# A change to a kernel

A Trainium2 kernel in raw Bass. Each change is traced through the code before it is run; then its result is given, and at the end why.

## The inputs

From the reference program:

~~~python
D_MODEL = 1024
BATCH = 1
SEQ = 256
DEPTH = 2
EPS = 1e-6
NEG_INF = -1e30
HEAD_DIM = 64
ATT_HEADS = 8
ATT_WIDTH = ATT_HEADS * HEAD_DIM
MOBA_BLOCK = 256
MOBA_TOPK = 3
MOBA_Q_CHUNK = 32
ROPE_THETA = 10000.0
CONV_WIDTH = 256
CONV_GROUPS = 4
CONV_KERNEL = 31
GLA_HEADS = 4
GLA_DK = 64
GLA_DV = 64
GLA_KWIDTH = GLA_HEADS * GLA_DK
GLA_VWIDTH = GLA_HEADS * GLA_DV
GLA_GATE_RANK = 16
GLA_TAU = 16.0
GLA_CHUNK = 64
MIX_WIDTH = ATT_WIDTH + CONV_WIDTH + GLA_VWIDTH
IN_WIDTH = 3 * ATT_WIDTH + 2 * CONV_WIDTH + 2 * GLA_KWIDTH + 2 * GLA_VWIDTH + GLA_GATE_RANK
D_FF = 2816
FFN_RES = 0.5
N_MOD = 9
DEPTH_2 = 4
N_MIXERS = 3
MEM_LEN = 256
DA_HEADS = 8
DA_QK_DIM = 64
DA_V_DIM = 2 * DA_QK_DIM
Q_BLOCK = 128
REL_BUCKETS = 32
REL_MAX_DIST = 128
HG_EXPAND = 128
HG_HEADS = D_MODEL // HG_EXPAND
HG_V_DIM = D_MODEL // HG_HEADS
HG_CHUNK = 64
SG_CHUNK = 128
SG_GROUPS = 8
SG_WIDTH = D_MODEL
SG_GROUP_DIM = SG_WIDTH // SG_GROUPS
CA_HEADS = 4
CA_HEAD_DIM = D_MODEL // CA_HEADS
def setup_inputs(seed=0):
    out = dict(first_inputs(seed))
    for name, value in second_inputs(seed + 1).items():
        if name != "x":
            out[name + "_2"] = value
    return out
def setup_inputs(seed=0):
    import zlib
    import numpy as np
    out = dict(_drawn_inputs(seed))
    spreads = {}
    factors = {'ffn1_norm': 2.807,
     'q_norm': 8.0,
     'k_norm': 8.0,
     'conv_b': 2.83,
     'conv_norm_g': 2.887,
     'conv_norm_b': 5.801,
     'gla_gate_b': 5.476,
     'gla_out_norm': 5.093,
     'ffn2_norm': 3.195,
     'norm_cross_2': 8.0,
     'norm_mem_2': 8.0,
     'norm_final_2': 2.819,
     'da_lk1_2': 3.573,
     'da_lk2_2': 6.297,
     'da_subln_2': 3.188,
     'hg_lower_bounds_2': 5.121,
     'hg_onorm_2': 6.033,
     'sg_vnorm_2': 8.0}
    for name, (base, spread) in spreads.items():
        noise = np.random.default_rng([zlib.crc32(name.encode()), seed]).standard_normal(out[name].shape)
        drawn = base * np.exp(spread * noise) if base else spread * noise
        out[name] = __import__('jax').numpy.asarray(drawn.astype(out[name].dtype))
    for name, factor in factors.items():
        out[name] = (out[name] * factor).astype(out[name].dtype)
    return out
~~~

## The kernel

This version passes the check below. Parts that the changes do not touch are left out, as marked.

~~~python
from contextlib import ExitStack
import numpy as np
import concourse.bass as bass
from concourse import mybir
F32 = mybir.dt.float32
F32R = mybir.dt.float32r
I32 = mybir.dt.int32
ALU = mybir.AluOpType
ACT = mybir.ActivationFunctionType
AX = mybir.AxisListType
P = 128
D = 1024
KT = D // P
S = 256
ST = S // P
DEPTH1 = 2
DEPTH2 = 4
DFF = 2816
STEPS = DFF // 256
HD = 64
EPS = 1e-6
NEG = -1e30
SLOTS = 4
UNIT = 2048
AHEAD = SLOTS - 1
N_MOD = 9
ADA_UNITS = N_MOD * D // 256
ADA_BUFS = 4
# ... lines 29 to 35 stand in the diff
                  ("level", 7 * 128), ("tril", 128), ("freq", 1), ("eps", 1), ("one", 1), ("bucket", 384)):
    CONST[_name] = (_at, _n)
    _at += _n
N_CONST = _at
N_RESIDENT = CONST["bucket"][0]
def shape_constants():
    c = np.zeros((P, N_CONST), np.float32)
    def put(name, a):
        at, n = CONST[name]
        c[:a.shape[0], at:at + n] = a
    i = np.arange(P)
    put("ident", np.eye(P))
    put("ones", np.ones((P, P)))
    put("block", (i[:, None] // HD == i[None, :] // HD).astype(np.float32))
    rope = np.zeros((P, P))
    for m in range(P):
        if m % HD < HD // 2:
            rope[m + HD // 2, m] = -1.0
        else:
            rope[m - HD // 2, m] = 1.0
    put("rope", rope)
    diagonal = np.where(i[None, :] <= i[:, None], 0.0, NEG)
    put("causal", np.concatenate([diagonal, np.zeros((P, P)), diagonal], 1))
    levels = []
    for n in range(7):
        m = 1 << n
        s, t = i[:, None], i[None, :]
        levels.append((s // (2 * m) == t // (2 * m)) & (s % (2 * m) < m) & (t % (2 * m) >= m))
    put("level", np.concatenate(levels, 1).astype(np.float32))
    put("tril", (i[None, :] <= i[:, None]).astype(np.float32))
    one_hot = np.zeros((BUCKETS + 1, 384), np.float32)
    exact = BUCKETS // 2
    for y in range(384):
        d = 255 - y
        if d < 0:
            one_hot[BUCKETS, y] = 1.0
            continue
        large = exact + int(np.float32(np.log(np.float32(max(d, exact)) / np.float32(exact)))
# ... lines 74 to 79 left out
    put("one", np.ones((P, 1)))
# ... lines 81 to 83 left out
    at = 0
# ... lines 85 to 95 left out
class Stage:
    def __init__(self, kind, i=None, gain=None, ready=None, bank=None, mod=None, source=None, free=None,
                 pos=None, reads=None, modnorm=None, units=None, src=None, name=None, l=None, mixer=None,
# ... lines 99 to 102 left out
        self.mod, self.source, self.free, self.pos = mod, source, free, pos
# ... lines 104 to 108 left out
class Unit:
    def __init__(self, pos, slot, use, read, what, cols=256, token_major=False, bank=True):
        self.pos, self.slot, self.use, self.read, self.bank = pos, slot, use, read, bank
        self.what, self.cols, self.token_major = what, cols, token_major
class Plan:
# ... lines 114 to 127 left out
    def columns(self, w, c0, n, what, token_major=False, cols=256, bank=True):
        view = w.rearrange("(k p) m -> p k m", p=P)
        return [self.unit(view[:, :, c0 + 256 * i:c0 + 256 * i + cols], KT * cols, (what, i), cols, token_major, bank)
                for i in range(n)]
    def ffn(self, w_in, w_out):
        self.slot = 0
        a_view = w_in.rearrange("(k p) m -> p k m", p=P)
        st = Stage(kind="ffn", uses=list(self.uses), reads=list(self.reads), pos=len(self.stream))
# ... lines 136 to 142 left out
        ab(0)
        self.slot = 2
        self.slot = 0
        for j in range(1, STEPS):
            ab(j)
            out(j - 1)
        self.slot = 2
        out(STEPS - 1)
        self.slot = 0
        return st
def build(nc, a, out):
    ctx = ExitStack()
    with ctx:
        def sb(name, shape, dt=F32):
            return ctx.enter_context(nc.sbuf_tensor(name, shape, dt))
        def sem(name):
            return ctx.enter_context(nc.semaphore(name))
        raw = sb("raw", [P, SLOTS, UNIT])
        whi = sb("whi", [P, SLOTS, UNIT], F32R)
        wlo = sb("wlo", [P, SLOTS, UNIT], F32R)
        x = sb("x", [P, KT, S])
        hhi = sb("hhi", [P, KT, S], F32R)
        hlo = sb("hlo", [P, KT, S], F32R)
        mhi = sb("mhi", [P, KT, S], F32R)
        mlo = sb("mlo", [P, KT, S], F32R)
        ghi = sb("ghi", [P, 2, S], F32R)
        glo = sb("glo", [P, 2, S], F32R)
        con = sb("con", [P, N_RESIDENT])
        vec = sb("vec", [P, 4, P])
        mods = sb("mods", [P, 2 * N_MOD * KT])
        gain = sb("gain", [P, KT])
        scale_out = sb("scale_out", [P, KT])
        silu_c = sb("silu_c", [P, KT])
        taps = sb("taps", [P, DEPTH1, 2, CONV_K])
        rstd = sb("rstd", [P, 2, S])
        cs = sb("cs", [P, 2, S])
        gate_w = sb("gate_w", [P, DEPTH1, S])
# ... lines 180 to 186 stand in the diff
            at, n = CONST[name]
            return con[0:rows, at:at + n]
        ident, ones, block = const("ident"), const("ones"), const("block")
        eps = const("eps")
        def col(name, i=0, n=1):
            tile, at = ROWS[name]
            return vec[:, tile, at + i:at + i + n]
        def work(at, *dims):
            n = int(np.prod(dims))
            v = W[:, at:at + n]
            if len(dims) == 2:
                return v.rearrange("p (a b) -> p a b", a=dims[0])
            if len(dims) == 3:
                return v.rearrange("p (a b c) -> p a b c", a=dims[0], b=dims[1])
            return v
# ... lines 202 to 208 stand in the diff
        pos_i = raw[:, 3, 1408:1664].bitcast(I32)
        bias_rows, bias_cols = raw[:, 3, 1664:1696], raw[:, 3, 1696:1704]
        bias_vec = raw[:, 3, 1664:2048]
        angle, turns, turned_sin, turned_cos = (raw[:, 2, 256 * n:256 * (n + 1)] for n in range(4))
        bias_line = raw[:, 2, 1024:1408]
        lb = raw[:, 2, 1408:1536].rearrange("p (n c) -> p n c", n=16)
        lam_in = raw[:, 2, 1536:2048].rearrange("p (n c) -> p n c", n=4)
        mq, mk, mv = work(0, 4, S), work(1024, 4, S), work(2048, ST, 512)
        m_s, m_pt = work(3072, 2, 384), work(3840, 2, 384)
        conv_h, conv_acc = work(3072, 2, S + CONV_K - 1), work(3072 + 2 * (S + CONV_K - 1), 2, S)
        m_sq, m_rs = work(4608, 512), work(5120, 512)
        m_t, m_rope = work(5632, 2, 512), work(6656, 512)
        c_q, c_k, c_f = work(7168, 2, S), work(7680, 2, S), work(8192, 2, S)
        c_v, c_r = work(8704, ST, S), work(9216, 2, S)
        c_A = work(9728, 4, 3 * P)
        gate_min, gate_abs, conv_sq = work(9728, 2, S), work(10240, 2, S), work(10752, 512)
        conv_y = work(11264, 2, S)
        c_g, conv_sig = conv_sq[:, 0:256], conv_y
        dq, dk, dv = work(0, KT, S), work(2048, KT, S), work(4096, ST, D)
        d_bias, d_s, d_pt = work(6144, 8, S), work(8192, 2, 2, 384), work(9728, 2, 384)
        d_sq, d_rs = work(10496, 512), work(11008, 512)
        hq, hk, hf, hv = work(0, KT, S), work(2048, KT, S), work(4096, KT, S), work(6144, ST, D)
        h_A = work(8192, 8, 3 * P)
        h_sq, h_rs, h_gate = work(4096, 512), work(4608, 512), work(2048, KT, S)
        su, sv = work(0, KT, S), work(2048, ST, D)
        s_wT, s_bias, s_w, s_t = work(4096, 8, P), work(5120, 8, P), work(6144, 8, P), work(7168, 2, 512)
        s_junk = work(8192, D)
        xk, xv, xq = work(2048, KT, S), work(4096, ST, D), work(6144, KT, S)
        x_p, x_pt = work(8192, 2, 512), work(9216, 2, 512)
        landed = [sem(f"unit_landed{i}") for i in range(SLOTS)]
        hi_done = [sem(f"unit_hi{i}") for i in range(SLOTS)]
        lo_done = [sem(f"unit_lo{i}") for i in range(SLOTS)]
        used = [sem(f"unit_used{i}") for i in range(SLOTS)]
        read = [sem(f"bank_read{i}") for i in range(SLOTS)]
        q = {n: sem(n) for n in (
            "const_in mem_in token_in rows_in misc_in bias_out aux_in "
            "rows_turned misc_turned bias_mm vec_copied tok_turned tok_copied pro_v pro_s c_ready "
            "ada_sum ada_red ada_col "
# ... lines 247 to 253 left out
        ada_landed = [sem(f"ada_landed{i}") for i in range(ADA_BUFS)]
# ... lines 255 to 259 left out
        PRO = Lane("pro_v", "vec cols line pos ang sin_a sin_b sin_c sin_d sin_e sin_f sin cos_a cos_b cos_c "
# ... lines 261 to 271 left out
        def norm(name, i, ready, bank, mod=None, source=None):
            st = Stage(kind="norm", i=take("norm"), gain=(name, KT * i), ready=ready, bank=bank, mod=mod,
                       source=source, free=last_use[0], pos=len(plan.stream), reads=list(plan.reads),
# ... lines 275 to 333 left out
                stages[-1].free = [(q["level_cp"], LEVELS * tree + 8)]
                stages.append(Stage(kind="hgrn_out", units=gate, last=gate[-1], tree=tree, gn=take("gn", 4)))
                w_out = a["hg_w_out_2"][j]
            else:
                w = a["sg_w_in_2"][j]
                units = project("sgu", plan.columns(w, 0, 4, "su") + plan.columns(w, D, 4, "sv", token_major=True))
                stages.append(Stage(kind="sgu", units=units, last=units[-1]))
                w_out = a["sg_w_out_2"][j]
            ready = out_project(w_out)
            wkv = a["ca_w_kv_2"][i]
            kunits = project("cross", plan.columns(wkv, 0, 4, "xk"), src="mem")
            norm("norm_cross_2", i, ready, 4)
            vunits = project("cross", plan.columns(wkv, D, 4, "xv", token_major=True), src="mem")
            qunits = project("cross", plan.columns(a["ca_w_q_2"][i], 0, 4, "xq"))
            stages.append(Stage(kind="cross", units=kunits + vunits + qunits, last=qunits[-1], heads=take("heads", 4),
                                pairs=take("pairs", 4)))
            ready = out_project(a["ca_w_o_2"][i])
            norm("norm_ffn_2", i, ready, 4)
            ready = ffn(a["ffn_w_gu_2"][i], a["ffn_w_down_2"][i])
        norm("norm_final_2", 0, ready, 2, source="final")
        stages.append(Stage(kind="final"))
        current = None
        for st in stages:
            if st.kind == "norm" and st.source is None:
                current = st.i
            st.h = current
        n_norms = sum(st.kind == "norm" for st in stages)
        n_stream = len(plan.stream)
        def all_read(units):
            need = {}
            for u in units:
                if u.bank:
                    need[u.slot] = u.read + 1
            return [(read[s], n) for s, n in need.items()]
        def bank_read(u):
            return read[u.slot], u.read + 1
        def product_of(u):
            return used[u.slot], u.use + 1
        def split_ahead(split):
            at = [0]
            last = {}
            def ahead(pos):
                while at[0] < n_stream and at[0] <= pos + AHEAD:
                    s, use, _, size = plan.stream[at[0]]
                    if last.get(s, -1) >= max(pos, 0):
                        return
                    split(s, use, size)
                    last[s] = at[0]
                    at[0] += 1
            return ahead
        def tiles4(v, cols, keep=slice(None)):
            return v.rearrange("p (c t) -> p c t", t=cols)[:, keep, :]
        def ffn_pos(st, j):
            base = st.pos + 2 + 4 * (j - 1)
            return (st.pos, st.pos + 1, None, None) if j == 0 else (base, base + 1, base + 2, base + 3)
        def Lane_conv_s(l, k):
            return q["conv_s"], 4 * l + k
        def tree_base(n):
            return n
        SG_V = SG_T = 4
        MIX_F = (0, 20)
        def mixer_done(st):
            m = st.mixer
            if m.kind == "mix1":
                return [(q["conv_lo"], m.l + 1), (q["values_lo"], m.pairs + 4),
                        (q["tree_lo"], tree_base(m.tree) + 1)]
            if m.kind == "hgrn_out":
                return [(q["tree_lo"], tree_base(m.tree) + 4)]
            if m.kind == "sgu":
                return [(q["sgu_lo"], 4)]
            return [(q["values_lo"], m.pairs + 4)]
        def rows2(v):
            return v.rearrange("p (a b) -> p a b", a=2)
        def level_parts(v, m):
            return v.rearrange("p k (b h m) -> p (k b) h m", h=2, m=m)
        UPS = 1 + 3 * 7 - 1
        block_ = ctx.enter_context(nc.Block())
        @block_.sync
        def _(sp):
            sent = [0]
            def load(semaphore, dst, src):
                sp.dma_start(dst, src).then_inc(semaphore, 16)
            def stream(upto):
                while sent[0] < min(upto, n_stream):
# ... lines 418 to 429 left out
                    else:
                        load(landed[s], dst.rearrange("p (k m) -> p k m", k=KT), src)
                    sent[0] += 1
            def ada(u):
                l, w = divmod(u, ADA_UNITS)
                if u >= ADA_BUFS:
                    sp.wait_ge(q["ada_sum"], 8 * (2 * ((u - ADA_BUFS) // 2) + 2))
                view = a["ada_w"][l].rearrange("(k p) m -> p k m", p=P)
                load(ada_landed[u % ADA_BUFS], ada_raw[:, u % ADA_BUFS], view[:, :, 256 * w:256 * (w + 1)])
# ... lines 439 to 443 left out
            for st in stages:
                if st.kind == "prologue":
# ... lines 446 to 467 left out
                    for u in range(ADA_BUFS):
# ... lines 469 to 471 left out
                    for u in range(ADA_BUFS, 8):
# ... lines 473 to 477 left out
                elif st.kind == "ffn":
                    stream(st.pos + 2)
                    if st.ada:
                        u, per = st.ada
                        stream(st.pos + 2 + 4)
                        if st.i:
                            sp.wait_ge(q["norm_lo"], 8 * (st.h + 1))
                        for j in range(STEPS - 1):
                            stream(st.pos + 2 + 4 * min(j + 1, STEPS - 1))
                            for n in range(per[j]):
                                ada(u + n)
                            u += per[j]
                    stream(st.pos + 2 + 4 * (STEPS - 1) + 2)
                elif st.kind in ("project", "mix1", "out"):
                    if st.kind == "project" and st.name == "diff":
                        d = next(t for t in stages if t.kind == "diff" and t.units is st.units)
                        sp.wait_ge(q["ffn_lo"], STEPS * (3 + d.layer) + 1)
# ... lines 495 to 498 left out
                    if st.kind == "project" and st.name == "sgu":
                        sp.wait_ge(q["ffn_lo"], STEPS * 5 + 1)
                        load(q["aux_in"], s_w, a["sg_w_s_2"][0].rearrange("g t s -> t g s"))
                        load(q["aux_in"], s_bias, a["sg_b_s_2"][0].partition_broadcast(P))
                    stream(st.units[-1].pos + 1)
# ... lines 504 to 510 left out
        def _(pool):
            nc.gpsimd.memset(gate_w[96:128, :, :], 0.0).then_inc(q["pro_s"], 1)
            for s, use, _, size in plan.stream:
                if s in LO_ON_DVE:
# ... lines 515 to 521 left out
        def _(act):
# ... lines 523 to 528 left out
            ahead = split_ahead(round_hi)
            def prologue(st):
# ... lines 531 to 534 left out
                f(silu_c[:, :], col("c", 0, KT), ACT.Silu).then_inc(q["c_ready"], 1)
# ... lines 536 to 543 left out
            def start(st):
# ... lines 545 to 549 left out
                ahead(-1)
            def norm(st):
                i = st.i
                if i:
                    ahead(st.pos)
# ... lines 555 to 568 left out
                for k in range(KT):
# ... lines 570 to 576 left out
            def ffn(st):
                for j in range(STEPS):
                    pa, pb, o0, o1 = ffn_pos(st, j)
                    ahead(pa)
# ... lines 581 to 584 left out
                    ahead(pb)
                    if j:
                        ahead(o1)
# ... lines 588 to 591 left out
                ahead(ffn_pos(st, STEPS)[3] - 2)
# ... lines 593 to 605 left out
            def take_out(u):
                ahead(u.pos)
# ... lines 608 to 634 left out
            def mix1(st):
                us = st.units
                GA = 4 * st.l
                for n, u in enumerate(us):
# ... lines 639 to 657 left out
                    if 7 <= n <= 10:
                        ahead(us[n + 1].pos)
# ... lines 660 to 772 left out
            def outp(st):
                for u in st.units:
                    ahead(u.pos)
# ... lines 776 to 787 left out
        def _(dve):
            v = nc.vector
            stt, tt, ts = v.scalar_tensor_tensor, v.tensor_tensor, v.tensor_scalar
            def take_lo(s, use, size):
                if s not in LO_ON_DVE:
# ... lines 793 to 798 left out
            ahead = split_ahead(take_lo)
# ... lines 800 to 802 left out
            def prologue(st):
# ... lines 804 to 814 left out
                pro("pos", v.tensor_copy(angle, pos_i))
# ... lines 816 to 818 left out
                t2 = float(np.float32(np.round((turn - t1) * 2 ** 22) / 2 ** 22))
                t3 = float(turn - t1 - t2)
                magic = 1.5 * 2 ** 23
                for name, dst, shift in (("sin", turned_sin, 0.0), ("cos", turned_cos, 0.25)):
                    pro(name + "_a", ts(turns, angle, 1.0 / turn, shift, ALU.mult, ALU.add))
                    pro(name + "_b", ts(turns, turns, magic, None, ALU.add))
                    pro(name + "_c", ts(turns, turns, magic, None, ALU.subtract))
                    pro(name + "_d", stt(dst, turns, -t1, angle, ALU.mult, ALU.add))
                    pro(name + "_e", stt(dst, turns, -t2, dst, ALU.mult, ALU.add))
                    pro(name + "_f", stt(dst, turns, -t3, dst, ALU.mult, ALU.add))
                    if shift:
                        pro(name + "_g", ts(dst, dst, turn / 4, None, ALU.add))
                    pro(name, ts(dst, dst, 3.1415925, -3.1415925, ALU.min, ALU.max))
                tt(lam_in[:, 0, :], lam_in[:, 0, :], lam_in[:, 1, :], ALU.mult)
                pro("lam_m", tt(lam_in[:, 2, :], lam_in[:, 2, :], lam_in[:, 3, :], ALU.mult))
                v.tensor_reduce(lam[:, 4:6], rows2(lam_in[:, 0, :]), AX.X, ALU.add)
                pro("lam_s", v.tensor_reduce(lam[:, 6:8], rows2(lam_in[:, 2, :]), AX.X, ALU.add))
                dve.wait_ge(q["c_ready"], 4)
                pro("lam_d", tt(lam[:, 0:2], lam[:, 10:12], lam[:, 8:10], ALU.subtract))
                for j in range(2):
                    m = ts(lam[:, j:j + 1], lam[:, j:j + 1], -LAM_INIT[j], None, ALU.add)
                pro("lam", m)
                for j in range(2):
                    ts(lam[:, 12 + j:13 + j], col("da_subln_2", j), 1.0 - LAM_INIT[j], None, ALU.mult)
                pro("cols_s", ts(lam[:, 14:16], col("q_norm", 0, 2), 0.125, None, ALU.mult))
                bounds = col("hg_lower_bounds_2", 0, 32).rearrange("p (n k) -> p n k", n=4)
                pro("mx_a", tt(lb[:, 0, :], bounds[:, 0, :], bounds[:, 1, :], ALU.max))
                pro("mx_b", tt(lb[:, 0, :], lb[:, 0, :], bounds[:, 2, :], ALU.max))
                pro("mx_c", tt(lb[:, 0, :], lb[:, 0, :], bounds[:, 3, :], ALU.max))
                pro("mx_d", tt(lb[:, 4:8, :], bounds, lb[:, 0:1, :].broadcast_to([P, 4, KT]), ALU.subtract))
                dve.wait_ge(q["c_ready"], 5)
                pro("sum_a", tt(lb[:, 12, :], lb[:, 8, :], lb[:, 9, :], ALU.add))
                pro("sum_b", tt(lb[:, 12, :], lb[:, 12, :], lb[:, 10, :], ALU.add))
                pro("sum_c", tt(lb[:, 12, :], lb[:, 12, :], lb[:, 11, :], ALU.add))
                pro("inv", v.reciprocal(lb[:, 13, :], lb[:, 12, :]))
                pro("e0", tt(lb[:, 14, :], lb[:, 8, :], lb[:, 13, :], ALU.mult))
                pro("e1", tt(lb[:, 15, :], lb[:, 9, :], lb[:, 13, :], ALU.mult))
# ... lines 856 to 869 stand in the diff
                            dve.wait_ge(q["ada_sum"], 8 * u + 2 * k + c - 1)
                            m = stt(acc, w, silu_c[:, k:k + 1], acc, ALU.mult, ALU.add)
                        m.then_inc(q["ada_sum"], 1)
            def ada_columns(u0, u1, batch):
                dve.wait_ge(q["ada_red"], u1)
                for l in range(DEPTH1):
                    a0, a1 = max(2 * u0, 72 * l), min(2 * u1, 72 * (l + 1))
                    if a0 < a1:
                        m = tt(mods[:, a0:a1], ps[:, 3, a0:a1], vec[:, 2 + l, a0 - 72 * l:a1 - 72 * l], ALU.add)
                m.then_inc(q["ada_col"], 1)
                dve.wait_ge(q["ada_col"], batch)
            def start(st):
# ... lines 882 to 888 stand in the diff
                i = st.i
                if i:
                    ahead(st.pos)
                name, at = st.gain
                if st.mod is not None:
                    l, n = st.mod
                    sc = 72 * l + 8 * (3 * n + 1)
                    dve.wait_ge(q["norm_t"], 8 * i)
                    stt(gain[:, :], mods[:, sc:sc + 8], 1.0, col(name, at, KT), ALU.add, ALU.mult)\
                        .then_inc(q["norm_gain"], 1)
                    dve.wait_ge(q["norm_gain"], st.modnorm + 1)
                dve.wait_ge(q["norm_rs"], i + 1)
                for k in range(KT):
                    g = gain[:, k:k + 1] if st.mod is not None else col(name, at + k)
                    stt(norm_x[:, k, :], x[:, k, :], g, rstd[:, 1, :], ALU.mult, ALU.mult).then_inc(q["norm_t"], 1)
                if st.source == "final":
                    return
                hi, lo = (mhi, mlo) if st.source == "mem" else (hhi, hlo)
                for k in range(KT):
                    shift = 0.0
                    if st.mod is not None:
                        c = 72 * l + 24 * n + k
                        shift = mods[:, c:c + 1]
                    dve.wait_ge(q["norm_hi"], 8 * i + k + 1)
                    stt(lo[:, k, :], norm_x[:, k, :], shift, hi[:, k, :].bitcast(F32), ALU.add, ALU.subtract)\
                        .then_inc(q["norm_lo"], 1)
            def ffn(st):
                lo0 = STEPS * st.i
                for j in range(STEPS):
                    pa, pb, o0, o1 = ffn_pos(st, j)
                    ahead(pb)
                    dve.wait_ge(read[0], st.reads[0] + j + 1)
                    dve.wait_ge(used[1], st.uses[1] + j + 1)
# ... lines 922 to 936 stand in the diff
                if st.mod:
                    l, n = st.mod
                    c = 72 * l + 8 * (3 * n + 2)
                    if 4 * st.i > 0:
                        dve.wait_ge(q["x_new"], 4 * st.i)
                    ts(scale_out[:, :], mods[:, c:c + 8], 0.5, None, ALU.mult).then_inc(q["ffn_scale"], 1)
                    dve.wait_ge(q["ffn_scale"], st.i + 1)
                dve.wait_ge(used[3], st.uses[3] + STEPS)
                for p in range(4):
                    if st.mod:
                        for t in range(2):
                            k = 2 * p + t
                            m = stt(x[:, k, :], ps[:, 4 + p, 256 * t:256 * t + 256], scale_out[:, k:k + 1], x[:, k, :],
                                    ALU.mult, ALU.add)
# ... lines 951 to 956 stand in the diff
                    dve.wait_ge(*product_of(u))
                    if st.mod:
                        l, k3 = st.mod
                        for t in range(2):
                            k = 2 * n + t
                            c = 72 * l + 8 * (3 * k3 + 2) + k
                            m = stt(x[:, k, :], ps[:, u.slot, 256 * t:256 * t + 256], mods[:, c:c + 1], x[:, k, :],
                                    ALU.mult, ALU.add)
                    else:
                        m = tt(x[:, 2 * n:2 * n + 2, :], x[:, 2 * n:2 * n + 2, :], rows2(ps[:, u.slot, :]), ALU.add)
                    m.then_inc(read[u.slot], 1)
            COPIES = {
                "c_v": lambda i: c_v, "mv": lambda i: mv[:, :, 256 * i:256 * i + 256],
                "dv": lambda i: dv[:, :, 256 * i:256 * i + 256], "hv": lambda i: hv[:, :, 256 * i:256 * i + 256],
                "xv": lambda i: xv[:, :, 256 * i:256 * i + 256],
            }
            def take_out(u):
                ahead(u.pos)
                name, i = u.what
                if name == "hf":
                    dve.wait_ge(*bank_read(u))
                    for k in (2 * i, 2 * i + 1):
                        ts(hf[:, k, :], hf[:, k, :], lower[:, 1, k:k + 1], lower[:, 0, k:k + 1], ALU.mult, ALU.add)
                        m = ts(hk[:, k, :], hk[:, k, :], lower[:, 1, k:k + 1], None, ALU.mult)
                    m.then_inc(q["mix_f"], 1)
                if name in COPIES:
                    dve.wait_ge(*product_of(u))
                    v.tensor_copy(COPIES[name](i), rows2(ps[:, u.slot, :])).then_inc(read[u.slot], 1)
            def project(st):
                for u in st.units:
                    take_out(u)
            def scaled(g, src, gain_col, dst, rs):
                dve.wait_ge(q["gn_rs"], g + 1)
                stt(dst, src, gain_col, rs, ALU.mult, ALU.mult).then_inc(q["gn_out"], 1)
            def divide(J, j, n, parts):
                st_ = stat[:, j % 2]
                dve.wait_ge(q["exped"], J + 1)
# ... lines 994 to 1264 left out
        def _(pe):
            mm = nc.tensor.matmul
            def turn(dst, src):
                n = src.shape[0]
                return nc.tensor.transpose(dst, src, ident[0:n, 0:n])
            def weights(u):
                pe.wait_ge(hi_done[u.slot], u.use + 1)
                pe.wait_ge(lo_done[u.slot], u.use + 1)
            def product(dst, w, xh, xl, first, last):
                wh, wl = w
                mm(dst, wh, xh, start=first, stop=False)
                mm(dst, wh, xl, start=False, stop=False)
                return mm(dst, wl, xh, start=False, stop=last)
            def tiles(slot, cols=256):
                return [t[:, slot, 0:KT * cols].rearrange("p (k m) -> p k m", k=KT) for t in (whi, wlo)]
            def h_parts(src):
                return (mhi, mlo) if src == "mem" else (hhi, hlo)
            def unit(u, src, h, extra=()):
                weights(u)
                if u.read > 0:
                    pe.wait_ge(read[u.slot], u.read)
                for e in extra:
                    pe.wait_ge(*e)
                if src == "mem":
                    pe.wait_ge(q["norm_lo"], 8)
                xh, xl = h_parts(src)
                th, tl = tiles(u.slot, u.cols)
                for m in range(u.cols // P if not u.token_major else ST):
                    for k in range(KT):
                        if src == "h" and h is not None and m == 0:
                            pe.wait_ge(q["norm_lo"], 8 * h + k + 1)
                        c = slice(P * m, P * m + P)
                        dst = ps[:, u.slot, 256 * m:256 * m + 256]
                        if u.token_major:
                            first, last = k == 0, k == KT - 1
                            mm(dst, xh[:, k, c], th[:, k, :], start=first, stop=False)
                            mm(dst, xh[:, k, c], tl[:, k, :], start=False, stop=False)
                            o = mm(dst, xl[:, k, c], th[:, k, :], start=False, stop=last)
# ... lines 1303 to 1315 stand in the diff
                    if n:
                        pe.wait_ge(q["tok_copied"], p + 1)
                        pe.wait_ge(q["norm_ln"], 1)
                    for kk in range(2):
                        for t in range(ST):
                            at = 256 * kk + P * t
                            k = 2 * p + kk
                            o = turn(ps[:, 4 + p, at:at + P], tok[:, t, P * k:P * k + P])
                    o.then_inc(q["tok_turned"], 1)
            def prologue(st):
                pe.wait_ge(q["const_in"], 16)
                pe.wait_ge(q["mem_in"], 16)
                turn_tokens(0)
                n_rows = sum(2 if r in ("q_norm", "k_norm", "gla_out_norm") else 1 for r in ROWS)
                pe.wait_ge(q["rows_in"], 16 * n_rows)
                for t, n in enumerate((128, 105, 72, 72)):
                    o = turn(ps[:, 0, 128 * t:128 * t + n], rows[0:n, t, :])
                o.then_inc(q["rows_turned"], 1)
                pe.wait_ge(q["misc_in"], 16 * 9)
                for n in range(4):
                    turn(ps[:, 1, 32 * n:32 * n + CONV_K], conv_rows[0:CONV_K, n // 2, P * (n % 2):P * (n % 2) + P])
                turn(ps[0:BUCKETS, 1, 128:136], bias_rows[0:8, :]).then_inc(q["misc_turned"], 1)
                pe.wait_ge(*PRO.at(0, "cols"))
                mm(ps[0:8, 0, 0:384], bias_cols[0:BUCKETS + 1, :], bucket[0:BUCKETS + 1, :], start=True,
                   stop=True).then_inc(q["misc_turned"], 1)
            def start(st):
# ... lines 1342 to 1348 stand in the diff
                        pe.wait_ge(read[st.bank], st.reads[st.bank])
                for p in range(4):
                    pe.wait_ge(q["norm_sq"], 4 * st.i + p + 1)
                    for k in (2 * p, 2 * p + 1):
                        o = mm(ps[:, st.bank, 0:S], ones, norm_x[:, k, :], start=k == 0, stop=k == KT - 1)
                o.then_inc(q["norm_ss"], 1)
            def ffn(st):
                U, R = st.uses, st.reads
                lo0 = STEPS * st.i
                def weights_of(slot, n):
                    pe.wait_ge(hi_done[slot], U[slot] + n + 1)
                    pe.wait_ge(lo_done[slot], U[slot] + n + 1)
                def ab(slot, n, first=False):
                    weights_of(slot, n)
                    if not (isinstance(n, int) and R[slot] + n == 0):
                        pe.wait_ge(read[slot], R[slot] + n)
                    th, tl = tiles(slot)
                    for m in range(2):
                        for k in range(KT):
                            if first and m == 0:
                                pe.wait_ge(q["norm_lo"], 8 * st.h + k + 1)
                            c = slice(P * m, P * m + P)
                            o = product(ps[:, slot, 256 * m:256 * m + 256], (th[:, k, c], tl[:, k, c]), hhi[:, k, :],
                                        hlo[:, k, :], k == 0, k == KT - 1)
                    o.then_inc(used[slot], 1)
                def outs(n, first=False, last=False):
                    pe.wait_ge(q["ffn_lo"], n + (lo0 + 1))
                    for t in range(2):
                        weights_of(2 + t, n)
                        for m in range(KT):
                            w = (whi[:, 2 + t, P * m:P * m + P], wlo[:, 2 + t, P * m:P * m + P])
                            dst = ps[:, 4 + m // 2, 256 * (m % 2):256 * (m % 2) + 256]
                            for i, (a_, b_) in enumerate(((w[0], ghi), (w[0], glo), (w[1], ghi))):
                                o = mm(dst, a_, b_[:, t, :], start=first and t == 0 and i == 0 and m % 2 == 0,
                                       stop=last and t == 1 and i == 2 and m % 2 == 1, skip_group_check=True)
                        o.then_inc(used[2 + t], 1)
                ab(0, 0, first=True)
                ab(1, 0)
                def step(n, first=False):
                    ab(0, n + 1)
                    ab(1, n + 1)
                    outs(n, first)
# ... lines 1391 to 1398 stand in the diff
                        ada_pair(u0 + per[0] + per[1] - 4 + 2 * n)
                outs(STEPS - 1, last=True)
            def project(st):
                for n, u in enumerate(st.units):
                    unit(u, st.src, st.h, st.free if n == 0 else ())
            def group_sum(g, bank, src, what):
                pe.wait_ge(q["gn_sq"], g + 1)
                mm(ps[:, bank, :], what, src, start=True, stop=True).then_inc(q["gn_ss"], 1)
            def level(st, L, Q, K, heads, dst, part):
                base = UPS * st.tree
                if L:
                    pe.wait_ge(q["level_up"], base + (1 if L == 1 else 3 * L - 3))
                for h in range(heads):
                    rows_, tile = part(h)
                    d = dst(h, L)
                    if L == LEVELS - 1:
                        o = mm(d[:, 0:P], K[rows_, tile, 0:P], Q[rows_, tile, P:S], start=True, stop=True)
                        continue
                    for t in range(ST):
                        c = slice(P * t, P * t + P)
                        o = mm(d[:, c], K[rows_, tile, c], Q[rows_, tile, c], start=True, stop=True)
                o.then_inc(q["level_mm"], 1)
            def over_tokens(dst, V, cols, A):
                mm(dst[:, 0:S], V[:, 0, cols], A[:, 0:S], start=True, stop=False)
                return mm(dst[:, P:S], V[:, 1, cols], A[:, S:S + P], start=False, stop=True)
            def mix1(st):
                us, l = st.units, st.l
                for n, u in enumerate(us):
                    extra = [(q["gn_out"], st.gn + n - 9)] if n >= 10 else []
                    unit(u, "h", st.h, extra)
                    if n == 2:
                        pe.wait_ge(*bank_read(us[1]))
                        for t in range(2):
                            o = mm(ps[:, 7, 256 * t:256 * t + 256], gate_w[96:128, l, P * t:P * t + P],
                                   c_g[96:128, :], start=True, stop=True)
                        o.then_inc(q["gate_mm"], 1)
                    if 7 <= n <= 10:
# ... lines 1436 to 1442 left out
                mm(ps[:, 5, :], block, conv_acc, start=True, stop=True).then_inc(q["conv_mm"], 1)
                pe.wait_ge(q["conv_v"], 2 * l + 1)
                pe.wait_ge(q["conv_s"], 4 * l + 1)
                mm(ps[:, 5, :], block, conv_sq, start=True, stop=True).then_inc(q["conv_mm"], 1)
# ... lines 1447 to 1453 left out
                for j in range(8 + 3):
                    if j < 8:
# ... lines 1456 to 1459 left out
                        mm(d[:, 0:P], mq[rows_, tile, 0:P], mk[rows_, tile, 0:P], start=True, stop=True)
                        mm(d[:, P:384], mq[rows_, tile, P:S], mk[rows_, tile, :], start=True, stop=True)\
# ... lines 1462 to 1486 left out
            def rope(st, b):
# ... lines 1488 to 1492 left out
                mm(ps[:, 6 + b % 2, :], const("rope"), m_t[:, b % 2, :], start=True, stop=True)\
# ... lines 1494 to 1501 left out
            def diff(st):
                for w_, c in all_read(st.units):
                    pe.wait_ge(w_, c)
                for j in range(8 + 4):
                    if j < 8:
                        pe.wait_ge(q["masked"], st.masked + j - 1)
                        for c in range(2):
                            rows_ = slice(HD * c, HD * c + HD)
                            d = ps[:, (4, 0)[j % 2] + c, :]
                            mm(d[:, 0:P], dq[rows_, j, 0:P], dk[rows_, j, 0:P], start=True, stop=True)
                            o = mm(d[:, P:384], dq[rows_, j, P:S], dk[rows_, j, :], start=True, stop=True)
# ... lines 1513 to 1523 left out
                    if j >= 5 and j % 2:
                        g = st.gn + (j - 5) // 2
                        pe.wait_ge(q["gn_ln"], g)
                        group_sum(g, 2, d_sq, ones)
# ... lines 1528 to 1535 left out
            def hgrn_out(st):
                pe.wait_ge(q["level_cp"], LEVELS * (st.tree + 1))
                for pair in range(4):
# ... lines 1539 to 1543 left out
                    group_sum(st.gn + pair, 6, h_sq, ones)
            def sgu(st):
# ... lines 1546 to 1553 left out
                for p in range(4):
                    if p >= 2:
                        pe.wait_ge(q["sgu_v"], SG_T + 2 * p - 3)
                    for n in range(2):
                        g = 2 * p + n
                        for t in range(ST):
                            at = 256 * n + P * t
                            o = mm(ps[:, 6 + p % 2, at:at + P], sv[:, t, P * g:P * g + P], s_wT[:, g, :], start=True,
                                   stop=True)
                    o.then_inc(q["sgu_mm"], 1)
            def cross(st):
                for w_, c in all_read(st.units):
                    pe.wait_ge(w_, c)
                for j in range(4 + 3):
                    if j < 4:
                        J = st.heads + j
                        pe.wait_ge(q["exped"], J - 1)
                        for t in range(ST):
                            for k in range(2):
                                o = mm(ps[:, (4, 0)[j % 2], 256 * t:256 * t + 256], xq[:, 2 * j + k, P * t:P * t + P],
# ... lines 1574 to 1578 left out
                    if j >= 3:
# ... lines 1580 to 1582 left out
                        for n in range(2):
                            for k in range(ST):
                                c = 256 * h + P * n
                                o = mm(ps[:, (7, 3)[h % 2], 256 * n:256 * n + 256], xv[:, k, c:c + P],
# ... lines 1587 to 1617 left out
~~~

## The check

Each version is built for the chip and then run in the instruction-level simulator with its race detector on. The run must end, and the outputs must be finite and agree with the reference within bounds. A version can fail by a data race, a semaphore race, a deadlock, NaN or inf, wrong values, a read of memory that it has not written, or a refusal by the build. The simulator fills memory that was never written with NaN and refuses most reads of bytes that still belong to an earlier tile.

## Change 1, to the kernel above

~~~diff
--- before.py
+++ after.py
@@ -29,7 +29,7 @@
 CONV_K = 31
 TAU = 16.0
 BUCKETS = 32
-LO_ON_DVE = ()
+LO_ON_DVE = (0, 1, 2, 3)
 CONST = {}
 _at = 0
 for _name, _n in (("ident", 128), ("ones", 128), ("block", 128), ("rope", 128), ("causal", 384),
@@ -180,7 +180,7 @@
         lower = sb("lower", [P, 2, KT])
         lam = sb("lam", [P, 16])
         stat = sb("stat", [P, 2, 16])
-        W = sb("work", [P, 12288])
+        W = sb("work", [P, 12800])
         ps = ctx.enter_context(nc.psum_tensor("ps", [P, 8, 512], F32))
         scratch = nc.dram_tensor("bias_rows", (P, 8, 384), F32, kind="Internal").ap()
         def const(name, rows=P):
@@ -202,7 +202,7 @@
         norm_x = work(0, KT, S)
         silu_a, product = work(2048, 2, S), work(2560, 2, S)
         tok = work(2048, ST, D)
-        ada_acc, ada_raw = work(3584, 2, 256), work(4096, ADA_BUFS, KT, 256)
+        ada_acc, ada_raw = work(3584, 4, 256), work(4608, ADA_BUFS, KT, 256)
         rows = raw[:, 3, 0:512].rearrange("p (t c) -> p t c", t=4)
         conv_rows = raw[:, 3, 512:1024].rearrange("p (l c) -> p l c", l=DEPTH1)
         bucket = raw[:, 3, 1024:1408]
@@ -856,14 +856,16 @@
                 pro("lb_a", tt(lower[:, 0, :], lb[:, 14, :], lb[:, 15, :], ALU.add))
                 pro("lb", tt(lower[:, 0, :], lower[:, 0, :], lb[:, 14, :], ALU.subtract))
                 pro("lb_rest", ts(lower[:, 1, :], lower[:, 0, :], -1.0, 1.0, ALU.mult, ALU.add))
-            def ada_pair(u):
+            reduced = [0, 0]
+            def ada_pair(u, s=0):
                 for c in range(2):
                     dve.wait_ge(ada_landed[(u + c) % ADA_BUFS], 16 * ((u + c) // ADA_BUFS + 1))
-                if u > 1:
-                    dve.wait_ge(q["ada_red"], u)
+                if reduced[s]:
+                    dve.wait_ge(q["ada_red"], reduced[s])
+                reduced[s] = u + 2
                 for k in range(KT):
                     for c in range(2):
-                        w, acc = ada_raw[:, (u + c) % ADA_BUFS, k, :], ada_acc[:, c, :]
+                        w, acc = ada_raw[:, (u + c) % ADA_BUFS, k, :], ada_acc[:, 2 * s + c, :]
                         if k == 0:
                             m = ts(acc, w, silu_c[:, 0:1], None, ALU.mult)
                         else:
@@ -882,7 +884,7 @@
                 dve.wait_ge(q["c_ready"], 1)
                 dve.wait_ge(q["tok_turned"], 8)
                 for u in range(0, 8, 2):
-                    ada_pair(u)
+                    ada_pair(u, u // 2 % 2)
                 ada_columns(0, 8, 1)
                 ahead(-1)
             def norm(st):
@@ -922,15 +924,13 @@
                     if lo0 + j > 0:
                         dve.wait_ge(q["ffn_lo"], lo0 + j)
                     tt(product, silu_a, rows2(ps[:, 1, :]), ALU.mult).then_inc(read[1], 1)
-                    if j:
-                        ahead(o1)
+                    ahead(o1 if j else pb + 1)
                     dve.wait_ge(q["ffn_hi"], lo0 + j + 1)
                     tt(glo[:, :, :], product, ghi[:, :, :].bitcast(F32), ALU.subtract).then_inc(q["ffn_lo"], 1)
                     if st.ada and j < STEPS - 1:
                         u0, per = st.ada
-                        for u in range(u0 + sum(per[:j]), u0 + sum(per[:j + 1]), 2):
-                            ada_pair(u)
-                ahead(ffn_pos(st, STEPS)[3] - 2)
+                        for n in range(per[j] // 2):
+                            ada_pair(u0 + sum(per[:j]) + 2 * n, n)
                 if st.ada:
                     u0, per = st.ada
                     ada_columns(u0, u0 + sum(per), st.i + 2)
@@ -951,6 +951,7 @@
                     else:
                         m = tt(x[:, 2 * p:2 * p + 2, :], x[:, 2 * p:2 * p + 2, :], rows2(ps[:, 4 + p, :]), ALU.add)
                     m.then_inc(q["x_new"], 1)
+                ahead(ffn_pos(st, STEPS)[3] - 2)
             def outp(st):
                 for n, u in enumerate(st.units):
                     ahead(u.pos)
@@ -1303,13 +1304,13 @@
                         else:
                             o = product(dst, (th[:, k, c], tl[:, k, c]), xh[:, k, :], xl[:, k, :], k == 0, k == KT - 1)
                 o.then_inc(used[u.slot], 1)
-            def ada_pair(u):
+            def ada_pair(u, s=0):
                 pe.wait_ge(q["ada_sum"], 8 * (u + 2))
                 for c in range(2):
                     for t in range(2):
                         at = 2 * (u + c) + t
                         dst = ps[:, 3, at:at + 1] if isinstance(u, int) else ps[:, 3, bass.ds(at, 1)]
-                        o = mm(dst, ada_acc[:, c, P * t:P * t + P], ones[:, 0:1], start=True, stop=True)
+                        o = mm(dst, ada_acc[:, 2 * s + c, P * t:P * t + P], ones[:, 0:1], start=True, stop=True)
                 o.then_inc(q["ada_red"], 2)
             def turn_tokens(n):
                 for p in range(4):
@@ -1342,7 +1343,7 @@
                 pe.wait_ge(q["token_in"], 16)
                 turn_tokens(1)
                 for u in range(0, 8, 2):
-                    ada_pair(u)
+                    ada_pair(u, u // 2 % 2)
             def norm(st):
                 if st.bank < SLOTS:
                     if st.reads[st.bank] > 0:
@@ -1391,8 +1392,8 @@
                 u0, per = st.ada or (0, 10 * (0,))
                 for n in range(2):
                     step(n, n == 0)
-                    for u in range(u0 + sum(per[:n]), u0 + sum(per[:n + 1]), 2):
-                        ada_pair(u)
+                    for c in range(per[n] // 2):
+                        ada_pair(u0 + sum(per[:n]) + 2 * c, c)
                 with pe.Fori(2, STEPS - 1) as n:
                     step(n)
                     if st.ada:
~~~

### Trace

**Step 1. Hunks in order.**
- `LO_ON_DVE = (0, 1, 2, 3)`: every stream slot's low-part split (`wlo`, `lo_done`) moves from the pool queue to DVE.
- `W` grows from 12288 to 12800 floats.
- `ada_acc` has 4 rows at 3584..4608, and `ada_raw` moves to 4608..12800.
- DVE `ada_pair(u, s)`: the wait on `ada_red` uses `reduced[s]`, and the accumulator row is `2 * s + c`.
- DVE `start`: `s = u // 2 % 2`.
- DVE `ffn`: `ahead(o1 if j else pb + 1)`, ada pairs carry `s = n`, and the closing `ahead(ffn_pos(st, STEPS)[3] - 2)` leaves its place before `ada_columns`.
- That call reappears after the `x_new` loop.
- PE `ada_pair`, `start` and the first two ffn steps take the same `s`; the `Fori` keeps `s = 0`.

**Step 2. Does the larger `W` fit?** Bytes per partition:
- `raw`, `whi`, `wlo`: 3·32768 = 98304.
- `x`, `hhi`, `hlo`, `mhi`, `mlo`: 5·8192 = 40960, giving 139264.
- `ghi`, `glo`: 4096, giving 143360.
- `con`: 128·4 + 384 + 896 + 128 + 3 = 1923 floats = 7692, giving 151052.
- `vec` 2048, `mods` 576, three 32-byte tiles 96, `taps` 496, giving 154268.
- `rstd`, `cs`, `gate_w`: 6144, giving 160412.
- `lower`, `lam`, `stat`: 256, giving 160668.
- `W`: 51200, giving 211868.

The Trainium skill, under SBUF, gives 224 KiB less 16 KiB of descriptor scratch, which is about 208 KiB. About 1 KiB remains, and rounding `con` and `taps` up to 32 bytes costs only 36 bytes. The view ends are exact: 3584 + 1024 = 4608, and 4608 + 4·8·256 = 12800. It fits.

**Step 3. Are the two accumulator sets ordered?** Prologue pairs: u=0 (s=0), 2 (s=1), 4 (s=0), 6 (s=1).
- At u=4, `reduced[0]` is 2. PE's `o.then_inc(q["ada_red"], 2)` for pair 0 brings `ada_red` to 2, so PE has read rows 0 and 1.
- At u=6, `reduced[1]` is 4, which follows pair 2.
- At u=2 there is no wait. Set 1 lies at 4096..4608, past `tok`, which ends at 4096, so nothing there is pending. Set 0 overlaps `tok` and is covered by `dve.wait_ge(q["tok_turned"], 8)`.

`ada_sum` still rises by 16 a pair, so PE's `8 * (u + 2)` still means both sums of that pair are finished.

In ffn, PE's `Fori` addresses `u0 + per[0] + per[1] - 4 + 2 * n`, one pair a step. DVE therefore uses `n = 0` there, and both engines use set 0. For steps 0 and 1 both engines use the index within the step. The values of `per[0]` and `per[1]` are in lines left out; a set index above 1 needs more than 4 units in a step, which the printed lines neither show nor exclude.

**Step 4. Who now writes `wlo`?** The pool loop tests `if s in LO_ON_DVE:`, and DVE's `take_lo` tests `if s not in LO_ON_DVE:`. Their bodies are left out, but the two tests are complementary: with all four slots listed, DVE is the engine that does the split. `weights_of` on PE waits `lo_done[slot]`, so each unit needs a DVE `ahead` call that reaches it early enough. DVE's `ahead` calls, idle before, now carry progress.

**Step 5. Do the DVE calls keep up in the first ffn trip?** Let B be `st.pos`. The stream is a0, b0 at B, B+1. Then for j = 1..10 it is a_j, b_j and two units of out(j-1) at B+2+4(j-1) onward, in slots 0, 1, 2, 3. out(10) is at B+42 (slot 2) and B+43 (slot 3), since `outs` uses `2 + t`.

At j=0, `ahead(B+1)` reaches a1 at B+2 and stops at b1, because `last[1] = B+1 >= B+1`. After the product, `ahead(B+2)` takes b1 and out(0) at B+3..B+5. Can the high parts arrive before `ffn_lo`? ACT's j=1 `ahead(pa)` is also `ahead(B+2)`. It comes after ACT's part of step 0, whose rounding needs DVE's product, and that has already been issued with `read[1]`. SP has sent through B+5 by `stream(st.pos + 2 + 4)`. No cycle shows here, apart from unseen ACT lines.

**Step 6. A middle trip, j=5.** The base is B+18.
- `ahead(B+19)` allows up to B+22, which is a6 in slot 0. Its predecessor a5 sits at B+18 and needs PE's `ab(0, 5)`, which follows `outs(3)` and needs only `ffn_lo` from DVE step 3.
- After the product, `ahead(B+21)` allows up to B+24. It takes b6 at B+23, then the first half of out(5) at B+24, whose slot 2 predecessor is B+20. That predecessor's use is in `outs(4)`, which waits on DVE step 4's `ffn_lo`, already issued.
- The second half of out(5), B+25, waits for the next step's `ahead(B+23)`: its predecessor is B+21, which is below 23.

So in each middle trip the second out unit, in slot 3, is split only by the following step's call.

**Step 7. The last trip, j=10, with no following step.** The base is B+38 and `o1` is B+41.
- `ahead(pb)` is `ahead(B+39)`. It stops at B+42, since `last[2] = B+40 >= B+39`.
- `ahead(o1)` is `ahead(B+41)`, and allows up to B+44. B+42 in slot 2 has `last[2] = B+40 < B+41`, so it is split. B+43 in slot 3 has `last[3] = B+41`, and `if last.get(s, -1) >= max(pos, 0): return` fires with equality. B+43 is left unsplit.

Which call splits it? `ffn_pos(st, STEPS)[3] - 2` is (B+42+3) - 2 = B+43, and `ahead(B+43)` would take it because B+41 < B+43. In the old order that call stood directly after the loop. It now stands after the final accumulation.

**Step 8. What lies between?** After the loop DVE may run `ada_columns`, which needs only PE work up to step 9, and the `scale_out` line. It then reaches `dve.wait_ge(used[3], st.uses[3] + STEPS)`. The eleventh increment of `used[3]` comes from PE's `outs(STEPS - 1, last=True)` at t=1. That pass begins with `weights_of(3, 10)`, whose `pe.wait_ge(lo_done[3], U[3] + 11)` needs the low part of B+43.

That low part is issued by DVE only in `ahead(B+43)`, behind the `used[3]` wait on the same in-order queue. DVE waits for PE, and PE waits for an instruction DVE has not reached. Could a norm or `outp` call cover it? They all come later in DVE's order. Could the pool? Step 4 shows slot 3 is taken from it.

**Step 9. The other moved order.** ACT keeps its own `ahead(ffn_pos(st, STEPS)[3] - 2)`, so `hi_done[3]` arrives; only `lo_done[3]` is missing. The cycle depends on no timing and occurs in the first ffn stage, whatever `st.ada` holds.

**Step 10. Weighing.** Space and the accumulator sets close, except for the unseen `per` values. The certain fault is the cycle DVE `used[3]` → PE `lo_done[3]` → DVE `ahead(B+43)`, met at the end of the first ffn on every schedule. The forecast is a deadlock.

Verdict before the run: it deadlocks (chance of passing: 3 in 100).

### Result

The version deadlocked.

~~~text
DeadlockException: Deadlock detected!
simulate(): machine quiescent with 48 timeline(s) still parked — deadlock:
  core 0 I-11592: parked on SemWait { wait: SyncWait { sync_type: semaphore, id: 111, ant_name: Some("unit_lo3"), wait_mode: sem_ge_imm, wait_value: Some(11), wait_reg: None }, receive_overhead_ns: 29 }
  core 0 I-1160
~~~

## Trying a fix

Step 8 found this cycle. The parked wait on `unit_lo3` for at least 11 is PE's `lo_done[3]` wait for B+43, the eleventh slot 3 unit of the first ffn. DVE issues that split only behind its `used[3]` wait. The message is cut after this first complete entry.

~~~diff
--- before.py
+++ after.py
@@ -942,4 +942,5 @@
                     ts(scale_out[:, :], mods[:, c:c + 8], 0.5, None, ALU.mult).then_inc(q["ffn_scale"], 1)
                     dve.wait_ge(q["ffn_scale"], st.i + 1)
+                ahead(ffn_pos(st, STEPS)[0])
                 dve.wait_ge(used[3], st.uses[3] + STEPS)
                 for p in range(4):
~~~

The added call is `ahead(B+42)`. With `last[3] = B+41` it splits B+43 before DVE waits for `used[3]`, then at most B+44 and B+45, and it stops at B+46. The moved call stays for that unit. Each predecessor's product has been issued without needing the final `x` update. The remaining risk is a left-out SP or ACT wait before B+44 or B+45, or a mixer whose DVE calls lag. Space and counts stay unchanged, so a pass is more likely than not. Chance of passing: 68 in 100.

The patched version passed the check.

The run confirms that splitting B+43 before DVE's `used[3]` wait breaks the cycle, and that no later wait deadlocks in the simulator; the patched version was not run on a chip. The patch cures the fault. It gives up part of the moved order: where the stream goes on, B+44 and B+45 are also split before the `x` update, though only B+43 has to be. The call left after the loop can still take B+46. The printed lines show no second place to mend. The message names no engine for the parked wait: that it is PE's is read from its semaphore and count and from the code, and part of SP's `stream` body is left out. Whichever engine made it, the missing increment is the split of B+43.

## Why change 1 failed

An instruction that another engine waits for must stand, on its own in-order queue, before any wait that can be met only after that engine has gone past its own. The order comes from the code, and the Trainium skill's page on PSUM gives the VectorE queue as strict FIFO. Before the change `LO_ON_DVE` was empty, so the pool queue made these splits, and the split of B+43 did not stand behind DVE's `used[3]` wait. A chip would hang on the failing version as well (not run).

The trace in hindsight. Steps 7 and 8 decided it: the equality at B+43, then the wait ahead of the only call that splits it. Step 6's "needs only `ffn_lo` from DVE step 3" is too narrow: `ab(0, 5)` also waits for the low part of a5, and `outs(3)` for those of out(3). DVE issues these splits in its steps 3 and 4, before the `ahead(B+19)` in question, so that step's finding stands. The patched version keeps the two accumulator sets and the larger `W`, so the simulator accepts both, and step 3's doubt about `per` caused no failure there. Step 4 rested on left-out bodies of `take_lo` and the pool loop, and step 5 on ACT lines partly left out; the deadlock and the pass after one added DVE call support the slot 3 part.

To carry over. When work that another engine waits for moves onto an in-order queue, run the look-ahead to the final trip and check that the call issuing the last unit precedes every wait that can be met only once that unit has been consumed.
